# A change to a kernel

A Trainium2 kernel in Tile for eight cores. Each change is traced through the code before it is run; then its result is given, and at the end why.

## The inputs

From the reference program:

~~~python
D_MODEL = 1024
BATCH = 1
SEQ = 2048
DEPTH = 1
HG_HEADS = 8
HG_DK = 128
HG_DV = D_MODEL // HG_HEADS
HG_CHUNK = 64
RET_HEADS = 8
RET_DV = D_MODEL // RET_HEADS
RET_DK = RET_DV // 2
RET_CHUNK = 128
ROPE_BASE = 10000.0
EPS = 1e-6
HG_Q = HG_HEADS * HG_DK
HG_V = HG_HEADS * HG_DV
RET_Q = RET_HEADS * RET_DK
RET_V = RET_HEADS * RET_DV
SPLITS = [HG_Q, HG_Q, HG_V, HG_V, RET_Q, RET_Q, RET_V, RET_V, D_MODEL, D_MODEL]
D_IN = sum(SPLITS)
kernel_name = "hybrid_hgrn2_retention_gated_block"
_drawn_inputs = setup_float32
def setup_float32(seed: int = 0) -> dict:
    key = jax.random.key(0)
    ks = jax.random.split(key, 12)
    f32 = jnp.float32
    x = jax.random.normal(ks[0], (BATCH, SEQ, D_MODEL), f32)
    c = jax.random.normal(ks[1], (BATCH, D_MODEL), f32)
    norm_g = 1.0 + 0.05 * jax.random.normal(ks[2], (DEPTH, D_MODEL), f32)
    w_ada = 0.5 * D_MODEL ** -0.5 * jax.random.normal(ks[3], (DEPTH, D_MODEL, 3 * D_MODEL), f32)
    b_ada = 0.02 * jax.random.normal(ks[4], (DEPTH, 3 * D_MODEL), f32)
    w_in = D_MODEL ** -0.5 * jax.random.normal(ks[5], (DEPTH, D_MODEL, D_IN), f32)
    hg_lb_logits = 0.5 * jax.random.normal(ks[6], (DEPTH + 1, HG_Q), f32)
    hg_norm_g = 1.0 + 0.05 * jax.random.normal(ks[7], (DEPTH, HG_V), f32)
    ret_norm_g = 1.0 + 0.05 * jax.random.normal(ks[8], (DEPTH, RET_V), f32)
    w_out = D_MODEL ** -0.5 * jax.random.normal(ks[9], (DEPTH, D_MODEL, D_MODEL), f32)
    final_g = 1.0 + 0.05 * jax.random.normal(ks[10], (D_MODEL,), f32)
    return {"x": x, "c": c, "norm_g": norm_g, "w_ada": w_ada, "b_ada": b_ada,
            "w_in": w_in, "hg_lb_logits": hg_lb_logits, "hg_norm_g": hg_norm_g,
            "ret_norm_g": ret_norm_g, "w_out": w_out, "final_g": final_g}
def setup_float32(seed=0):
    import zlib
    import numpy as np
    out = dict(_drawn_inputs(seed))
    spreads = {}
    factors = {'norm_g': 4.096, 'b_ada': 3.833, 'hg_lb_logits': 8.0, 'hg_norm_g': 8.0, 'ret_norm_g': 8.0}
    for name, (base, spread) in spreads.items():
        noise = np.random.default_rng([zlib.crc32(name.encode()), seed]).standard_normal(out[name].shape)
        drawn = base * np.exp(spread * noise) if base else spread * noise
        out[name] = __import__('jax').numpy.asarray(drawn.astype(out[name].dtype))
    for name, factor in factors.items():
        out[name] = (out[name] * factor).astype(out[name].dtype)
    return out
def setup_inputs():
    return {k: jnp.asarray(v).astype(jnp.bfloat16) for k, v in setup_float32(0).items()}
~~~

## The kernel

This version passes the check below.

~~~python
import numpy as np
import ml_dtypes
import concourse.bass as bass
from concourse import mybir
BF = mybir.dt.bfloat16
F32 = mybir.dt.float32
U16 = mybir.dt.uint16
A = mybir.AluOpType
AF = mybir.ActivationFunctionType
D, L, P = 1024, 2048, 128
NB, CB = 4, 4
EPS = 1e-6
GROUP = [list(range(8))]
LEVELS = (1, 2, 4, 8, 16, 32, 64)
def input_shard_spec():
    return {"c": (None, ("core_a", "core_b", "hbm")), "w_ada": (None, ("core_a", "core_b", "hbm"), None)}
def _tables():
    pos = np.arange(L, dtype=np.float64)
    inv = 1.0 / (10000.0 ** np.linspace(0.0, 1.0, 32))
    ang = pos[:, None] * inv[None, :]
    cs = np.stack([np.cos(ang), np.sin(ang)])
    cs = cs.reshape(2, 16, P, 32).transpose(2, 0, 1, 3)
    rot = np.zeros((8, P, 2, 16, 2, 32))
    gam = np.zeros((8, P, 1), np.float32)
    i = np.arange(P, dtype=np.float64)
    for h in range(8):
        g = 1.0 - 2.0 ** (-5.0 - h)
        rot[h, :, :, :, 0, :] = cs * (g ** (i + 1))[:, None, None, None]
        rot[h, :, :, :, 1, :] = cs * (g ** -(i + 1) * 64.0 ** -0.5)[:, None, None, None]
        gam[h] = g ** 128
    s = np.arange(P)[:, None]
    masks = np.zeros((P, 7 * 64 + P + P), np.uint16)
    for li, c in enumerate(LEVELS):
        t = np.array([u for u in range(P) if (u // c) % 2 == 1])[None, :]
        masks[:, li * 64:(li + 1) * 64] = (s // (2 * c) == t // (2 * c)) & ((s // c) % 2 == 0)
    masks[:, 448:448 + P] = np.eye(P)
    masks[:, 448 + P:] = s <= np.arange(P)[None, :]
    return (rot.reshape(8, P, 2048).astype(ml_dtypes.bfloat16), gam, masks,
            np.eye(P).astype(ml_dtypes.bfloat16))
def kernel(tc, ins, outs):
    nc = tc.nc
    ET = mybir.EngineType
    with tc.manual_schedule(engines={ET.PE, ET.DVE, ET.Activation, ET.Pool, ET.SP}):
        _kernel(tc, nc, ins, outs[0])
def _kernel(tc, nc, ins, out):
    V, S, G, T = nc.vector, nc.scalar, nc.gpsimd, nc.tensor
    rot_np, gam_np, mask_np, eye_np = _tables()
    rot_d = nc.inline_tensor(rot_np, name="rot_tab")
    gam_d = nc.inline_tensor(gam_np, name="gam_tab")
    mask_d = nc.inline_tensor(mask_np, name="mask_tab")
    eye_d = nc.inline_tensor(eye_np, name="eye_tab")
    with tc.sbuf_pool(name="const", bufs=1) as cp, \
            tc.sbuf_pool(name="work", bufs=2) as wp, \
            tc.psum_pool(name="psum", bufs=2) as pp:
        def ptile(tag, shape=(P, 512), dt=F32, bufs=2):
            return pp.tile(list(shape), dt, tag=tag, name=tag, bufs=bufs)
        def const(name, shape, dt=BF):
            return cp.tile(list(shape), dt, name=name)
        eye = const("eye", [P, P])
        rows = const("rows", [42, P])
        xt = [const(f"xt{j}", [P, D]) for j in range(2)]
        wada = const("wada", [P, 3 * D])
        W = const("W", [P, 8, 1152])
        wout = const("wout", [P, 8, D])
        rot = const("rot", [P, 2, 16, 64])
        gam = const("gam", [P, 1], F32)
        masks = const("masks", [P, 704], U16)
        gnrm = const("gnrm", [P, 2, P])
        fing = const("fing", [P, D])
        mhalf = const("mhalf", [P, 16], F32)
        ones = const("ones", [P, P])
        warm = const("warm", [P, 512])
        mall = const("mall", [P, 8, 16], F32)
        gall = const("gall", [P, 8, 8], F32)
        hTp = [const(f"hTp{j}", [P, 2, 8, 8, 64]) for j in range(2)]
        hT = [hTp[b // 2][:, b % 2] for b in range(NB)]
        mrecv = [const(f"mrecv{j}", [P, 8, P]) for j in range(2)]
        orecv = [const(f"orecv{j}", [P, 8, D]) for j in range(2)]
        csl32 = const("csl32", [P, 3], F32)
        csl = const("csl", [P, 1])
        ccol = const("ccol", [P, 1])
        S.dma_start(out=ccol[:], in_=ins["c"].rearrange("o p -> p o"))
        V.memset(mhalf[:], -0.5)
        S.activation(csl32[:, 2:3], mhalf[:, 0:1], AF.Sigmoid)
        S.dma_start(out=wada[:, 0:2048], in_=ins["w_ada"][0, :, 0:2048])
        pid = nc.sync.partition_id()
        SP = nc.sync
        def load_x(j, h):
            SP.dma_start(out=xt[j][64 * h:64 * h + 64, :],
                         in_=ins["x"][0, bass.ds(pid * 64 + 512 * (2 * j + h), 64), :])
        wi = ins["w_in"][0].rearrange("(k p) n -> p k n", p=P)
        def loadw(dst, src, n):
            SP.dma_start(out=W[:, :, dst:dst + n], in_=wi[:, :, bass.ds(pid * n + src, n)])
        def hold(ap):
            V.memset(ap, 0.0)
        load_x(0, 0)
        load_x(0, 1)
        SP.dma_start(out=eye[:], in_=eye_d[:, :])
        loadw(128, 1024, 128)
        SP.dma_start(out=rows[0:24, :], in_=ins["b_ada"].rearrange("o (k p) -> (o k) p", p=P))
        SP.dma_start(out=rows[24:32, :], in_=ins["norm_g"].rearrange("o (k p) -> (o k) p", p=P))
        SP.dma_start(out=rows[32:34, :], in_=ins["hg_lb_logits"][:, bass.ds(pid * 128, 128)])
        SP.dma_start(out=rows[34:42, :], in_=ins["final_g"].rearrange("(k p) -> k p", p=P))
        loadw(0, 0, 128)
        loadw(256, 2048, 128)
        SP.dma_start(out=wada[:, 2048:3072], in_=ins["w_ada"][0, :, 2048:3072])
        V.memset(warm[:], 0.0)
        V.memset(ones[:], 1.0)
        def dummy(n):
            pw = ptile("st", bufs=1)
            for _ in range(n):
                T.matmul(pw[:], ones[:], warm[:], start=True, stop=True)
        dummy(8)
        S.activation(csl32[:, 0:1], ccol[:], AF.Sigmoid)
        V.tensor_tensor(csl[:], ccol[:], csl32[:, 0:1], A.mult)
        mpart = const("mpart", [P, 24], F32)
        amod = const("amod", [P, 24], F32)
        gate = const("gate", [P, D])
        snd = [const(f"snd{b}", [P, 8, 64]) for b in range(NB)]
        xsq = const("xsq", [P, D])
        xn = [const(f"xn{j}", [P, D]) for j in range(2)]
        xr = const("xr", [P, 8], F32)
        pt = ptile("tr", (P, 1024), BF, 1)
        cc_box = tc.collective(replica_groups=GROUP, sems=15, stream="all",
                               shared_outs=[mall[:], gall[:]] + hT + [t[:] for t in mrecv] + [t[:] for t in orecv])
        cc = cc_box.__enter__()
        def bcast(i, dst, src, pat, kw="repeat"):
            inc = cc.remote_dma_broadcast_einops(dst, src, remote_sem=cc.sems[i], **{kw: pat})
            cc.wait_inc(cc.sems[i], inc, acquire=[dst])
        RP, HP, AP_ = "R p f -> S p R f", "R p k f -> S p k R f", "R p S f -> S p R f"
        pm = ptile("proj")
        for n in range(16):
            T.matmul(pm[:, n:n + 1], wada[:, 128 * n:128 * n + 128], csl[:], start=True, stop=True)
        V.tensor_copy(mpart[:, 0:16], pm[:, 0:16])
        dummy(9)
        bcast(0, mall[:], mpart[:, 0:16], RP)
        def xnorm(j):
            S.activation(xsq[:, 0:640], xt[j][:, 0:640], AF.Square, accum_out=xr[:, 4 * j:4 * j + 1])
            V.tensor_tensor(xsq[:, 640:1024], xt[j][:, 640:1024], xt[j][:, 640:1024], A.mult)
            V.tensor_reduce(xr[:, 4 * j + 1:4 * j + 2], xsq[:, 640:1024], mybir.AxisListType.X, A.add)
        def xscale(j):
            G.tensor_tensor(xr[:, 4 * j + 2:4 * j + 3], xr[:, 4 * j:4 * j + 1], xr[:, 4 * j + 1:4 * j + 2], A.add)
            G.tensor_scalar(xr[:, 4 * j + 2:4 * j + 3], xr[:, 4 * j + 2:4 * j + 3], 1.0 / D, EPS, A.mult, A.add)
            G.tensor_tensor(xr[:, 4 * j + 3:4 * j + 4], xr[:, 4 * j + 2:4 * j + 3], mhalf[:, 0:1], A.pow)
        def xmul(j):
            for h in range(2):
                V.tensor_scalar(xn[j][:, 512 * h:512 * h + 512], xt[j][:, 512 * h:512 * h + 512], xr[:, 4 * j + 3:4 * j + 4], None, A.mult)
        def xtrans(j):
            res = []
            for g in range(2):
                px = ptile("lev", (P, 512), BF)
                for k in range(4):
                    T.transpose(px[:, 128 * k:128 * k + 128], xn[j][:, 512 * g + 128 * k:512 * g + 128 * k + 128], eye[:])
                res.append(px[:].rearrange("p (k h i) -> p k h i", k=4, h=2))
            return res
        cols = const("cols", [P, 42], F32)
        lb = const("lb", [P, 4], F32)
        xnorm(0)
        xscale(0)
        T.transpose(pt[:, 0:42], rows[:], eye[0:42, 0:42])
        V.tensor_copy(cols[:], pt[:, 0:42])
        xmul(0)
        px0 = xtrans(0)
        V.tensor_copy(snd[0][:, 0:4], px0[0][:, :, 0, :])
        bcast(1, hT[0][:, 0:4], snd[0][:, 0:4], HP)
        S.copy(snd[0][:, 4:8], px0[1][:, :, 0, :])
        bcast(2, hT[0][:, 4:8], snd[0][:, 4:8], HP)
        V.tensor_reduce(amod[:, 0:16], mall[:].rearrange("p r f -> p f r"), mybir.AxisListType.X, A.add)
        V.tensor_tensor(amod[:, 0:16], amod[:, 0:16], cols[:, 0:16], A.add)
        V.scalar_tensor_tensor(amod[:, 8:16], amod[:, 8:16], 1.0, cols[:, 24:32], A.add, A.mult)
        for g in range(2):
            S.copy(snd[1][:, 4 * g:4 * g + 4], px0[g][:, :, 1, :])
        hold(W[0:1, 0, 384:385])
        loadw(384, 4096, 64)
        loadw(448, 4608, 64)
        loadw(512, 5120, 128)
        load_x(1, 0)
        load_x(1, 1)
        SP.dma_start(out=masks[:], in_=mask_d[:, :])
        V.tensor_tensor(lb[:, 0:1], cols[:, 32:33], cols[:, 33:34], A.subtract)
        S.activation(lb[:, 1:2], lb[:, 0:1], AF.Sigmoid)
        S.activation(lb[:, 2:3], lb[:, 0:1], AF.Sigmoid, scale=-1.0)
        G.tensor_scalar(lb[:, 3:4], lb[:, 2:3], -1.0, None, A.mult)
        pmg = ptile("o")
        for n in range(8):
            T.matmul(pmg[:, n:n + 1], wada[:, 2048 + 128 * n:2176 + 128 * n], csl[:], start=True, stop=True)
        dummy(8)
        def half(c):
            return slice(64 * (c % 2), 64 * (c % 2) + 64)
        Rbs = [const(f"Rbs{i}", [P, CB, P]) for i in range(2)]
        kTp = const("kTp", [P, CB, P])
        G.memset(kTp[:], 0.0)
        for i in range(2):
            G.memset(Rbs[i][:], 0.0)
        Asb = [const(f"Asb{i}", [P, CB, P]) for i in range(2)]
        qkr = [const(f"qkr{i}", [P, 2, 2, 2, 64]) for i in range(2)]
        for i in range(2):
            G.memset(Asb[i][:], 0.0)
        ofin = [const(f"ofin{j}", [P, D]) for j in range(2)]
        pending = []
        hooks = {}
        def defer(n, fn):
            pending.append([n, fn])
        def tick():
            for it in pending:
                it[0] -= 1
            ready = [it for it in pending if it[0] <= 0]
            pending[:] = [it for it in pending if it[0] > 0]
            for _, fn in ready:
                fn()
        def flush():
            while pending:
                tick()
        st = [dict() for _ in range(NB)]
        def projT(b, col):
            ps = ptile("proj")
            o4 = ps[:].rearrange("p (r i c) -> p c r i", r=2, c=CB)
            for k in range(8):
                T.matmul(o4, W[:, k, col:col + 128],
                         hT[b][:, k].rearrange("p (c r) i -> p c r i", r=2), start=(k == 0), stop=(k == 7))
                if k == 3:
                    tick()
                    yield None
            tick()
            yield ps
        def projN(b, c, lo, hi):
            ps = ptile("proj")
            for k in range(8):
                T.matmul(ps[:, 0:hi - lo], hT[b][:, k].rearrange("p r i -> p (r i)")[:, 128 * c:128 * c + 128],
                         W[:, k, lo:hi], start=(k == 0), stop=(k == 7))
                if k == 3:
                    tick()
                    yield None
            tick()
            yield ps
        def gen_qf(b):
            d = st[b]
            for ps in projT(b, 128):
                if ps is None:
                    yield
            sg = wp.tile([P, 512], F32, name="sg", bufs=1)
            S.activation(sg[:], ps[:], AF.Sigmoid)
            d["f"] = f = wp.tile([P, P, CB], F32, name="f")
            d["kk"] = kk = wp.tile([P, P, CB], BF, name="kk")
            d["Tf"] = Tf = [f[:]]
            d["Tb"] = Tb = []
            G.tensor_scalar(f[:].rearrange("p t c -> p (t c)"), sg[:], lb[:, 2:3], lb[:, 1:2], A.mult, A.add)
            n = P
            for _ in range(7):
                n //= 2
                tf = wp.tile([P, n, CB], F32, name=f"tf{n}", bufs=(2 if n == 1 else 1))
                pr = Tf[-1].rearrange("p (n two) c -> p n two c", two=2)
                G.tensor_tensor(tf[:], pr[:, :, 0, :], pr[:, :, 1, :], A.mult)
                Tf.append(tf[:])
            defer(1, lambda: V.tensor_scalar(kk[:].rearrange("p t c -> p (t c)"), sg[:], lb[:, 3:4], lb[:, 2:3], A.mult, A.add))
            def tbcopy(i):
                def go():
                    tb = wp.tile([P, P >> i, CB], BF, name=f"tb{P >> i}")
                    S.copy(tb[:], Tf[i])
                    Tb.append(tb[:])
                return go
            for i in range(7):
                defer(2 + i, tbcopy(i))
            yield
            for ps in projT(b, 0):
                if ps is None:
                    yield
            sq = wp.tile([P, 512], BF, name="sq", bufs=1)
            S.activation(sq[:], ps[:], AF.Sigmoid)
            d["q"] = q = wp.tile([P, P, CB], BF, name="q")
            defer(1, lambda: V.tensor_tensor(q[:].rearrange("p t c -> p (t c)"), ps[:], sq[:], A.mult))
            yield
        def gen_v(b):
            d = st[b]
            d["vv"] = vv = wp.tile([P, CB, 384], BF, name="vv")
            m1 = wp.tile([P, CB, 2, 2, 32], BF, name="m1", bufs=1)
            m2 = wp.tile([P, CB, 2, 2, 32], BF, name="m2", bufs=1)
            qkr_ = qkr[b % 2]
            qk = vv[:, :, 128:256].rearrange("p c (a h d) -> p c a h d", a=2, h=2)
            def rotary(c0):
                cc = slice(c0, c0 + 2)
                for hh in range(2):
                    cs = [rot[:, w, CB * b + c0:CB * b + c0 + 2, :].rearrange("p c (a d) -> p c a d", a=2) for w in range(2)]
                    G.tensor_tensor(m1[:, cc, :, hh, :], qk[:, cc, :, hh, :], cs[0], A.mult)
                    G.tensor_tensor(m2[:, cc, :, hh, :], qk[:, cc, :, hh, :], cs[1], A.mult)
                rv_ = qkr_[:, c0 // 2].rearrange("p a c (h d) -> p c a h d", h=2)
                G.tensor_tensor(rv_[:, :, :, 0, :], m1[:, cc, :, 0, :], m2[:, cc, :, 1, :], A.subtract)
                G.tensor_tensor(rv_[:, :, :, 1, :], m1[:, cc, :, 1, :], m2[:, cc, :, 0, :], A.add)
            for c in range(CB):
                for ps in projN(b, c, 256, 640):
                    if ps is None:
                        yield
                S.copy(vv[:, c, :], ps[:, 0:384])
                if c % 2:
                    rotary(c - 1)
                yield
        def gen_g(b):
            d = st[b]
            sz = wp.tile([P, CB, 512], BF, name="sz", bufs=1)
            zz = wp.tile([P, CB, 256], BF, name="zz", bufs=1)
            d["gg"] = gg = wp.tile([P, CB, 256], BF, name="gg")
            def mult_z(c, ps):
                return lambda: V.tensor_tensor(zz[:, c, :], ps[:, 0:256], sz[:, c, 0:256], A.mult)
            def mult_g(c):
                cc = slice(c - 1, c + 1)
                return lambda: V.tensor_tensor(gg[:, cc], zz[:, cc], sz[:, cc, 256:512], A.mult)
            for c in range(CB):
                for ps in projN(b, c, 640, 1152):
                    if ps is None:
                        yield
                S.activation(sz[:, c, :], ps[:], AF.Sigmoid)
                defer(1, mult_z(c, ps))
                if c % 2:
                    cc = slice(c - 1, c + 1)
                    G.tensor_tensor(sz[:, cc, 256:512], sz[:, cc, 256:512],
                                    gnrm[:].rearrange("p a e -> p (a e)").unsqueeze(1).to_broadcast([P, 2, 256]), A.mult)
                    defer(3, mult_g(c))
                yield
        def gen_att(b):
            d = st[b]
            q, kk, Tf, Tb, vv = d["q"], d["kk"], d["Tf"], d["Tb"], d["vv"]
            qf = q[:].rearrange("p t c -> p (t c)")
            Ab = Asb[b % 2]
            qkr_ = qkr[b % 2]
            qT = wp.tile([P, 2, P], BF, name="qT", bufs=1)
            sc = wp.tile([P, CB, P], BF, name="sc", bufs=1)
            kt = wp.tile([P, CB, P], BF, name="kt", bufs=1)
            def ret_t():
                pq = ptile("tr", (P, 1024), BF, 1)
                for g in range(4):
                    T.transpose(pq[:, 128 * g:128 * g + 128], qkr_[:, g // 2, g % 2].rearrange("p c d -> p (c d)"), eye[:])
                pv = pq[:, 0:512].rearrange("p (n a t) -> p a n t", n=2, a=2)
                S.copy(qT[:], pv[:, 0])
                for c in range(2):
                    S.copy(kTp[half(c)].rearrange("p (n two) t -> p two n t", two=2)[:, c], pv[half(c), 1])
            def ret_s():
                pscr = ptile("lev")
                for c in range(CB):
                    T.matmul(pscr[:, 128 * c:128 * c + 128], kTp[:, c, :], qT[:, c // 2, :], start=True, stop=True)
                V.tensor_tensor(sc[:], pscr[:].rearrange("p (c t) -> p c t", c=CB),
                                masks[:, 576:704].unsqueeze(1).to_broadcast([P, CB, P]), A.mult)
            def ret_u():
                pst = ptile("st", bufs=1)
                for c in range(CB):
                    T.matmul(pst[half(c), 128 * c:128 * c + 128], qkr_[:, c // 2, 1, c % 2, :], vv[:, c, 256:384], start=True, stop=True)
                d["R"] = Rn = wp.tile([P, CB, P], F32, name="Rn")
                d["Rb"] = Rb = Rbs[b % 2]
                for c in range(CB):
                    prev = Rn[half(c), c - 1] if c else (st[b - 1]["R"][half(c), CB - 1] if b else None)
                    new = pst[half(c), 128 * c:128 * c + 128]
                    if prev is None:
                        V.tensor_copy(Rn[half(c + 1), 0], new)
                    else:
                        V.scalar_tensor_tensor(Rn[half(c + 1), c], prev, gam[half(c)], new, A.mult, A.add)
                for c in range(2):
                    S.activation(Rb[half(c + 1)].rearrange("p (n two) t -> p two n t", two=2)[:, c],
                                 Rn[half(c + 1)].rearrange("p (n two) t -> p two n t", two=2)[:, c], AF.Copy, scale=gam[half(c + 1)])
            def intra(lhs, vo):
                po = ptile("o")
                for c in range(CB):
                    T.matmul(po[:, 128 * c:128 * c + 128], lhs(c), vv[:, c, vo:vo + 128], start=(c == 0), stop=False,
                             skip_group_check=True)
                return po
            def inter(po, lhs, key):
                for c in range(CB):
                    if b or c:
                        T.matmul(po[:, 128 * c:128 * c + 128], lhs(c), d[key][:, c - 1] if c else st[b - 1][key][:, CB - 1],
                                 start=False, stop=(c == CB - 1), skip_group_check=True)
            def norms(a, po, step=CB):
                for c0 in range(0, CB, step):
                    cs = slice(c0, c0 + step)
                    for c in range(c0, c0 + step):
                        S.activation(junk[:], po[:, 128 * c:128 * c + 128], AF.Square, accum_out=ss[:, a, c:c + 1])
                    G.tensor_scalar(ss[:, a, cs], ss[:, a, cs], 1.0 / P, EPS, A.mult, A.add)
                    G.tensor_tensor(rs[:, a, cs], ss[:, a, cs], mhalf[:, 0:step], A.pow)
            def gated(a, po):
                for c in range(CB):
                    V.scalar_tensor_tensor(m_[:, a, c, :], po[:, 128 * c:128 * c + 128], rs[:, a, c:c + 1],
                                           d["gg"][:, c, 128 * a:128 * a + 128], A.mult, A.mult)
            ss = wp.tile([P, 2, CB], F32, name="ss")
            rs = wp.tile([P, 2, CB], F32, name="rs")
            junk = wp.tile([P, P], BF, name="junk")
            m_ = wp.tile([P, 2, CB, P], BF, name="m_")
            pd = ptile("lev")
            for c in range(CB):
                T.matmul(pd[:, 128 * c:128 * c + 128], kk[:, :, c], q[:, :, c], start=True, stop=True)
            V.tensor_tensor(qf, qf, Tb[0].rearrange("p t c -> p (t c)"), A.mult)
            V.copy_predicated(Ab[:], masks[:, 448:576].unsqueeze(1).to_broadcast([P, CB, P]),
                              pd[:].rearrange("p (c t) -> p c t", c=CB))
            yield 1
            if b:
                send_m(b - 1)
            for li, c2 in enumerate(LEVELS):
                qv = q[:].rearrange("p (n two w) c -> p n two w c", two=2, w=c2)
                kv = kk[:].rearrange("p (n two w) c -> p n two w c", two=2, w=c2)
                nb = 64 // c2
                pl_ = ptile("lev")
                for c in range(CB):
                    T.matmul(pl_[:, 64 * c:64 * c + 64].rearrange("p (n w) -> p n w", w=c2),
                             kk[:, :, c], qv[:, :, 1, :, c], start=True, stop=True)
                tbv = Tb[li].rearrange("p (n two) c -> p n two c", two=2)
                for dst, src in ((qv[:, :, 1], tbv[:, :, 0, :]), (kv[:, :, 0], tbv[:, :, 1, :])):
                    V.tensor_tensor(dst, dst, src.unsqueeze(2).to_broadcast([P, nb, c2, CB]), A.mult)
                Av = Ab[:].rearrange("p c (n two w) -> p c n two w", two=2, w=c2)
                if c2 == 64 or c2 == 1:
                    ov = Av[:, :, 0, 1, :] if c2 == 64 else Av[:, :, :, 1, 0]
                    V.copy_predicated(ov, masks[:, 64 * li:64 * li + 64].unsqueeze(1).to_broadcast([P, CB, 64]),
                                      pl_[:, 0:256].rearrange("p (c t) -> p c t", c=CB))
                else:
                    V.copy_predicated(
                        Av[:, :, :, 1, :],
                        masks[:, 64 * li:64 * li + 64].rearrange("p (n w) -> p n w", w=c2).unsqueeze(1).to_broadcast([P, CB, nb, c2]),
                        pl_[:, 0:256].rearrange("p (c n w) -> p c n w", c=CB, w=c2))
                yield 1
                if li == 2:
                    ret_t()
                    yield 0.5
                if li == 3:
                    ret_s()
                    yield 0.5
                if li == 4:
                    ret_u()
                    yield 1.5
                if li == 6:
                    poB = intra(lambda c: sc[:, c, :], 256)
                    inter(poB, lambda c: qT[:, c // 2, :], "Rb")
                    norms(1, poB)
                    yield 0.5
            pk = ptile("tr", (P, 1024), BF, 1)
            for c in range(CB):
                T.transpose(pk[:, 128 * c:128 * c + 128], kk[:, :, c], eye[:])
            S.copy(kt[:].rearrange("p c d -> p (c d)"), pk[:, 0:512])
            yield 1.5
            pst = ptile("st", bufs=1)
            for c in range(CB):
                T.matmul(pst[:, 128 * c:128 * c + 128], kt[:, c, :], vv[:, c, 0:128], start=True, stop=True)
            d["S"] = Sn = wp.tile([P, CB, P], F32, name="Sn")
            d["Sb"] = Sb = wp.tile([P, CB, P], BF, name="Sb")
            for c in range(CB - (b == NB - 1)):
                prev = Sn[:, c - 1] if c else (st[b - 1]["S"][:, CB - 1] if b else None)
                if prev is None:
                    V.tensor_copy(Sn[:, 0], pst[:, 0:128])
                else:
                    V.scalar_tensor_tensor(Sn[:, c], prev, Tf[7][:, 0, c:c + 1], pst[:, 128 * c:128 * c + 128], A.mult, A.add)
            S.copy(Sb[:, 0:CB - 1], Sn[:, 0:CB - 1])
            if b < NB - 1:
                S.copy(Sb[:, CB - 1], Sn[:, CB - 1])
            yield 1
            poA = intra(lambda c: Ab[:, c, :], 0)
            yield 1.5
            inter(poA, lambda c: q[:, :, c], "Sb")
            norms(0, poA, 2)
            if b == NB - 1:
                hooks["norms"]()
            yield 1
            if b == NB - 1:
                flush()
            gated(1, poB)
            yield 1.5
            for h in range(2):
                for c in (2 * h, 2 * h + 1):
                    V.scalar_tensor_tensor(m_[:, 0, c, :], poA[:, 128 * c:128 * c + 128], rs[:, 0, c:c + 1],
                                           d["gg"][:, c, 0:128], A.mult, A.mult)
                V.tensor_tensor(m_[:, 0, 2 * h:2 * h + 2], m_[:, 0, 2 * h:2 * h + 2], m_[:, 1, 2 * h:2 * h + 2], A.add)
            d["m_"] = m_
            if b == NB - 1:
                yield 1.5
                send_m(b)
        def send_m(b):
            m_ = st[b]["m_"]
            pmt = ptile("tr", (P, 1024), BF, 1)
            mT = wp.tile([P, 512], BF, name="mT")
            for c in range(CB):
                T.transpose(pmt[:, 128 * c:128 * c + 128], m_[:, 0, c, :], eye[:])
            S.copy(mT[:], pmt[:, 0:512])
            if b == NB - 1:
                hooks["trans"]()
            mdst = mrecv[b // 2][:, :, 64 * (b % 2):64 * (b % 2) + 64]
            bcast(7 + b, mdst, mT[:].rearrange("p (s f) -> p s f", s=8), AP_, "rearrange")
            if b == NB - 1:
                hooks["sent"]()
        def fin_state(blocks, sem):
            j = blocks[0] // 2
            lo, hi = 64 * (blocks[0] % 2), 64 * (blocks[-1] % 2) + 64
            return dict(j=j, lo=lo, hi=hi, blocks=blocks, sem=sem, of=ofin[j], orv=orecv[j][lo:hi],
                        fs=wp.tile([P, 4], F32, name="fs", bufs=3), py=[None, None])
        def fin_mm(F):
            j, hi = F["j"], F["hi"]
            for hh in range(2):
                F["py"][hh] = py = ptile("proj")
                T.matmul(py[0:hi], eye[:, 0:hi], xt[j][:, 512 * hh:512 * hh + 512], start=True, stop=False)
                for k in range(8):
                    T.matmul(py[0:hi], mrecv[j][:, k, 0:hi], wout[:, k, 512 * hh:512 * hh + 512], start=False, stop=(k == 7))
                    if k == 3:
                        tick()
                        yield None
                tick()
                yield hh
        def fin_sq(F, hh):
            lo, hi = F["lo"], F["hi"]
            junk = wp.tile([P, 512], BF, name="fj", bufs=1)
            S.activation(junk[lo:hi], F["py"][hh][lo:hi], AF.Square, accum_out=F["fs"][lo:hi, hh:hh + 1])
        def fin_rstd(F, E):
            lo, hi, fs = F["lo"], F["hi"], F["fs"]
            E.tensor_tensor(fs[lo:hi, 2:3], fs[lo:hi, 0:1], fs[lo:hi, 1:2], A.add)
            E.tensor_scalar(fs[lo:hi, 2:3], fs[lo:hi, 2:3], 1.0 / D, EPS, A.mult, A.add)
            G.tensor_tensor(fs[lo:hi, 3:4], fs[lo:hi, 2:3], mhalf[lo:hi, 0:1], A.pow)
        def fin_send(F):
            lo, hi, j = F["lo"], F["hi"], F["j"]
            bcast(F["sem"], F["orv"], F["of"][lo:hi], RP)
            for b in F["blocks"]:
                SP.dma_start(out=out[0, 512 * b:512 * b + 512, :].rearrange("(r i) d -> i r d", i=64),
                             in_=orecv[j][64 * (b % 2):64 * (b % 2) + 64, :, :])
        class FinT:
            def __init__(self, b):
                self.b, self.lo = b, 64 * (b % 2)
                self.of, self.orv = ofin[1][self.lo:self.lo + 64], orecv[1][self.lo:self.lo + 64]
                self.fs = wp.tile([P, 2], F32, name="fsT")
            def resid(self):
                lo = self.lo
                self.py = ptile("proj")
                for n in range(8):
                    T.matmul(self.py[:, 64 * n:64 * n + 64], xt[1][lo:lo + 64, 128 * n:128 * n + 128], eye[lo:lo + 64, lo:lo + 64],
                             start=(n == 0), stop=False, skip_group_check=True)
            def mm(self, n):
                for k in range(8):
                    T.matmul(self.py[:, 64 * n:64 * n + 64], wout[:, k, 128 * n:128 * n + 128],
                             mrecv[1][:, k, self.lo:self.lo + 64], start=False, stop=(k == 7), skip_group_check=True)
            def evict(self):
                self.sq = wp.tile([P, 8, 64], BF, name="sqT", bufs=1)
                self.yg = wp.tile([P, 8, 64], BF, name="ygT", bufs=1)
                S.activation(self.sq[:].rearrange("p n t -> p (n t)"), self.py[:], AF.Square)
                V.tensor_tensor(self.yg[:], self.py[:].rearrange("p (n t) -> p n t", n=8),
                                cols[:, 34:42].unsqueeze(2).to_broadcast([P, 8, 64]), A.mult)
            def rstd(self):
                ps = ptile("st", bufs=1)
                for n in range(8):
                    T.matmul(ps[self.lo:self.lo + 64, 0:1], self.sq[:, n, :], ones[:, 0:1], start=(n == 0), stop=(n == 7))
                V.tensor_scalar(self.fs[self.lo:self.lo + 64, 0:1], ps[self.lo:self.lo + 64, 0:1], 1.0 / D, EPS, A.mult, A.add)
                G.tensor_tensor(self.fs[self.lo:self.lo + 64, 1:2], self.fs[self.lo:self.lo + 64, 0:1], mhalf[self.lo:self.lo + 64, 0:1], A.pow)
            def trans(self):
                self.pt = ptile("tr", (P, 1024), BF, 1)
                for n in range(8):
                    T.transpose(self.pt[self.lo:self.lo + 64, 128 * n:128 * n + 128], self.yg[:, n, :], eye[:])
            def scale(self):
                V.tensor_scalar(self.of[:, 0:512], self.pt[self.lo:self.lo + 64, 0:512], self.fs[self.lo:self.lo + 64, 1:2], None, A.mult)
                S.activation(self.of[:, 512:1024], self.pt[self.lo:self.lo + 64, 512:1024], AF.Copy, scale=self.fs[self.lo:self.lo + 64, 1:2])
            def send(self, sem, lo=0, hi=D):
                bcast(sem, self.orv[:, :, lo:hi], self.of[:, lo:hi], RP)
            def store(self, lo=0, hi=D):
                SP.dma_start(out=out[0, 512 * self.b:512 * self.b + 512, lo:hi].rearrange("(r i) d -> i r d", i=64),
                             in_=self.orv[:, :, lo:hi])
        def gen_finT(F):
            F.resid()
            for n in range(8):
                F.mm(n)
                if n % 2:
                    tick()
                    yield
            F.evict()
            defer(2, F.rstd)
            defer(2, F.trans)
            defer(3, lambda: (F.scale(), F.send(12), F.store()))
        def gen_fin_early(blocks, sem):
            F = fin_state(blocks, sem)
            lo, hi, of = F["lo"], F["hi"], F["of"]
            yb = wp.tile([P, D], F32, name="yb", bufs=1)
            for hh in fin_mm(F):
                if hh is not None:
                    fin_sq(F, hh)
                    S.copy(yb[lo:hi, 512 * hh:512 * hh + 512], F["py"][hh][lo:hi])
                yield
            fin_rstd(F, G)
            def scale(hh):
                cs = slice(512 * hh, 512 * hh + 512)
                return lambda: S.activation(of[lo:hi, cs], yb[lo:hi, cs], AF.Copy, scale=F["fs"][lo:hi, 3:4])
            def finish():
                V.tensor_tensor(of[lo:hi], of[lo:hi], fing[lo:hi], A.mult)
                fin_send(F)
            defer(2, scale(0))
            defer(2, scale(1))
            defer(3, finish)
        def run(*gens):
            for g in gens:
                for _ in g:
                    pass
            flush()
        def chain(*gens):
            for g in gens:
                yield from g
        def merge(a, b, scale=1.0):
            acc = 0.5
            for w in a:
                acc += w * scale
                if acc < 1.0:
                    tick()
                while acc >= 1.0:
                    if next(b, tick) is tick:
                        tick()
                    acc -= 1.0
            for _ in b:
                pass
            flush()
        for k in range(8):
            if k % 3 == 2:
                S.activation(hT[0][:, k], hT[0][:, k], AF.Identity, bias=amod[:, k:k + 1], scale=amod[:, 8 + k:9 + k])
            else:
                V.tensor_scalar(hT[0][:, k], hT[0][:, k], amod[:, 8 + k:9 + k], amod[:, k:k + 1], A.mult, A.add)
        def affine(b):
            for k in range(8):
                V.tensor_scalar(snd[b][:, k, :], snd[b][:, k, :], amod[:, 8 + k:9 + k], amod[:, k:k + 1], A.mult, A.add)
            bcast(b + 2, hT[b], snd[b][:], HP)
        affine(1)
        hold(W[0:1, 0, 640:641])
        SP.dma_start(out=rot[:].rearrange("p a b c -> p (a b c)"), in_=rot_d[bass.ds(pid, 1), :, :].rearrange("o p f -> (o p) f"))
        SP.dma_start(out=gam[:], in_=gam_d[bass.ds(pid, 1), :, :].rearrange("o p f -> (o p) f"))
        loadw(640, 3072, 128)
        loadw(768, 6144, 128)
        loadw(896, 7168, 128)
        loadw(1024, 8192, 128)
        SP.dma_start(out=gnrm[:, 0, :], in_=ins["hg_norm_g"][:, bass.ds(pid * 128, 128)].to_broadcast([P, P]))
        SP.dma_start(out=gnrm[:, 1, :], in_=ins["ret_norm_g"][:, bass.ds(pid * 128, 128)].to_broadcast([P, P]))
        SP.dma_start(out=wout[:], in_=ins["w_out"][0].rearrange("(k p) n -> p k n", p=P))
        SP.dma_start(out=fing[:], in_=ins["final_g"].rearrange("(o n) -> o n", o=1).to_broadcast([P, D]))
        V.tensor_copy(mpart[:, 16:24], pmg[:, 0:8])
        bcast(6, gall[:], mpart[:, 16:24], RP)
        def gen_x1():
            yield
            yield
            yield
            xnorm(1)
            xscale(1)
            yield
            yield
            yield
            V.tensor_reduce(amod[:, 16:24], gall[:].rearrange("p r f -> p f r"), mybir.AxisListType.X, A.add)
            V.tensor_tensor(amod[:, 16:24], amod[:, 16:24], cols[:, 16:24], A.add)
            xmul(1)
            yield
            yield
            px1 = xtrans(1)
            for g in range(2):
                for h in range(2):
                    S.copy(snd[2 + h][:, 4 * g:4 * g + 4], px1[g][:, :, h, :])
            yield
            yield
            affine(2)
            affine(3)
        def gen_gate():
            yield
            dg = xsq[:].rearrange("p (k e) -> p k e", k=8)
            for k in range(8):
                V.tensor_scalar(dg[:, k], eye[:], amod[:, 16 + k:17 + k], None, A.mult)
            yield
            yield
            yield
            for h in range(2):
                pg = ptile("o")
                for k in range(4):
                    T.matmul(pg[:, 128 * k:128 * k + 128], ones[:], dg[:, 4 * h + k], start=True, stop=True)
                S.copy(gate[:, 512 * h:512 * h + 512], pg[:])
        def both(a, b):
            for _ in a:
                next(b, None)
                yield
            for _ in b:
                yield
        run(both(chain(gen_qf(0), gen_v(0)), gen_x1()))
        def gen_wout():
            for k in range(8):
                V.tensor_tensor(wout[:, k, :], wout[:, k, :], gate[:], A.mult)
                yield
                yield
        merge(gen_att(0), both(chain(gen_qf(1), gen_g(0), gen_v(1)), gen_gate()), 1.03)
        merge(gen_att(1), both(chain(gen_qf(2), gen_g(1), gen_v(2)), gen_wout()), 1.03)
        merge(gen_att(2), chain(gen_qf(3), gen_g(2), gen_fin_early([0, 1], 11), gen_v(3)), 1.25)
        F2, F3 = FinT(2), FinT(3)
        hooks["norms"] = lambda: dummy(12)
        hooks["trans"] = lambda: dummy(5)
        hooks["sent"] = lambda: None
        merge(gen_att(3), chain(gen_g(3), gen_finT(F2)), 0.9)
        F3.resid()
        for n in range(8):
            F3.mm(n)
        F3.evict()
        F3.rstd()
        F3.trans()
        F3.scale()
        for hh in range(2):
            F3.send(13 + hh, 512 * hh, 512 * hh + 512)
        for hh in range(2):
            F3.store(512 * hh, 512 * hh + 512)
        cc_box.__exit__(None, None, None)
~~~

## The check

Each version is built for the chip and then run in the instruction-level simulator with its race detector on. The run must end, and the outputs must be finite and agree with the reference within bounds. A version can fail by a data race, a semaphore race, a deadlock, NaN or inf, wrong values, a read of memory that it has not written, or a refusal by the build. The simulator fills memory that was never written with NaN and refuses most reads of bytes that still belong to an earlier tile. Tile gives a tile its slot at its first write; tiles of one tag take their slots in the order in which the code first writes them, while other ready work may be reordered; a deadlock over slots is found when the kernel is built. The race detector takes semaphore waits and drains, with what follows from them, as order. Queue order serves between TensorE's matmuls and transposes, except in the row-tile case below; on another engine it does not order a compute instruction's write after an earlier compute instruction's read, whatever the distance. It also counts as data races, when nothing orders them, two engines on one PSUM bank and 32-partition quadrant, reads included; two matmuls from different row tiles of one tiling mode into one bank and quadrant; and two Pool instructions in which different Q7 cores both read or both write the same 16 partitions, the cores being counted from each operand's start partition. A wait on an engine's compute instruction covers its earlier compute instructions. Most reads of SBUF or PSUM bytes last written under another tensor's name are refused, padding included.

## Change 1, to the kernel above

~~~diff
--- before.py
+++ after.py
@@ -198,7 +198,6 @@
             G.memset(Asb[i][:], 0.0)
         ofin = [const(f"ofin{j}", [P, D]) for j in range(2)]
         pending = []
-        hooks = {}
         def defer(n, fn):
             pending.append([n, fn])
         def tick():
@@ -305,6 +304,10 @@
                 cc = slice(c - 1, c + 1)
                 return lambda: V.tensor_tensor(gg[:, cc], zz[:, cc], sz[:, cc, 256:512], A.mult)
             for c in range(CB):
+                if b == NB - 1 and c == 3:
+                    flush()
+                    gated(b, 0)
+                    defer(2, lambda: trans_m(b, 0))
                 for ps in projN(b, c, 640, 1152):
                     if ps is None:
                         yield
@@ -318,7 +321,7 @@
                 yield
         def gen_att(b):
             d = st[b]
-            q, kk, Tf, Tb, vv = d["q"], d["kk"], d["Tf"], d["Tb"], d["vv"]
+            q, kk, Tf, Tb = d["q"], d["kk"], d["Tf"], d["Tb"]
             qf = q[:].rearrange("p t c -> p (t c)")
             Ab = Asb[b % 2]
             qkr_ = qkr[b % 2]
@@ -342,7 +345,7 @@
             def ret_u():
                 pst = ptile("st", bufs=1)
                 for c in range(CB):
-                    T.matmul(pst[half(c), 128 * c:128 * c + 128], qkr_[:, c // 2, 1, c % 2, :], vv[:, c, 256:384], start=True, stop=True)
+                    T.matmul(pst[half(c), 128 * c:128 * c + 128], qkr_[:, c // 2, 1, c % 2, :], d["vv"][:, c, 256:384], start=True, stop=True)
                 d["R"] = Rn = wp.tile([P, CB, P], F32, name="Rn")
                 d["Rb"] = Rb = Rbs[b % 2]
                 for c in range(CB):
@@ -358,7 +361,7 @@
             def intra(lhs, vo):
                 po = ptile("o")
                 for c in range(CB):
-                    T.matmul(po[:, 128 * c:128 * c + 128], lhs(c), vv[:, c, vo:vo + 128], start=(c == 0), stop=False,
+                    T.matmul(po[:, 128 * c:128 * c + 128], lhs(c), d["vv"][:, c, vo:vo + 128], start=(c == 0), stop=False,
                              skip_group_check=True)
                 return po
             def inter(po, lhs, key):
@@ -373,14 +376,10 @@
                         S.activation(junk[:], po[:, 128 * c:128 * c + 128], AF.Square, accum_out=ss[:, a, c:c + 1])
                     G.tensor_scalar(ss[:, a, cs], ss[:, a, cs], 1.0 / P, EPS, A.mult, A.add)
                     G.tensor_tensor(rs[:, a, cs], ss[:, a, cs], mhalf[:, 0:step], A.pow)
-            def gated(a, po):
-                for c in range(CB):
-                    V.scalar_tensor_tensor(m_[:, a, c, :], po[:, 128 * c:128 * c + 128], rs[:, a, c:c + 1],
-                                           d["gg"][:, c, 128 * a:128 * a + 128], A.mult, A.mult)
             ss = wp.tile([P, 2, CB], F32, name="ss")
-            rs = wp.tile([P, 2, CB], F32, name="rs")
+            d["rs"] = rs = wp.tile([P, 2, CB], F32, name="rs")
             junk = wp.tile([P, P], BF, name="junk")
-            m_ = wp.tile([P, 2, CB, P], BF, name="m_")
+            d["m_"] = wp.tile([P, 2, CB, P], BF, name="m_")
             pd = ptile("lev")
             for c in range(CB):
                 T.matmul(pd[:, 128 * c:128 * c + 128], kk[:, :, c], q[:, :, c], start=True, stop=True)
@@ -388,8 +387,6 @@
             V.copy_predicated(Ab[:], masks[:, 448:576].unsqueeze(1).to_broadcast([P, CB, P]),
                               pd[:].rearrange("p (c t) -> p c t", c=CB))
             yield 1
-            if b:
-                send_m(b - 1)
             for li, c2 in enumerate(LEVELS):
                 qv = q[:].rearrange("p (n two w) c -> p n two w c", two=2, w=c2)
                 kv = kk[:].rearrange("p (n two w) c -> p n two w c", two=2, w=c2)
@@ -412,28 +409,21 @@
                         masks[:, 64 * li:64 * li + 64].rearrange("p (n w) -> p n w", w=c2).unsqueeze(1).to_broadcast([P, CB, nb, c2]),
                         pl_[:, 0:256].rearrange("p (c n w) -> p c n w", c=CB, w=c2))
                 yield 1
-                if li == 2:
-                    ret_t()
-                    yield 0.5
-                if li == 3:
-                    ret_s()
-                    yield 0.5
-                if li == 4:
-                    ret_u()
-                    yield 1.5
-                if li == 6:
-                    poB = intra(lambda c: sc[:, c, :], 256)
-                    inter(poB, lambda c: qT[:, c // 2, :], "Rb")
-                    norms(1, poB)
-                    yield 0.5
+                if b and li < 3:
+                    if li < 2:
+                        gated(b - 1, li)
+                    else:
+                        send_m(b - 1)
             pk = ptile("tr", (P, 1024), BF, 1)
             for c in range(CB):
                 T.transpose(pk[:, 128 * c:128 * c + 128], kk[:, :, c], eye[:])
             S.copy(kt[:].rearrange("p c d -> p (c d)"), pk[:, 0:512])
-            yield 1.5
+            yield 1
+            ret_t()
+            yield 1
             pst = ptile("st", bufs=1)
             for c in range(CB):
-                T.matmul(pst[:, 128 * c:128 * c + 128], kt[:, c, :], vv[:, c, 0:128], start=True, stop=True)
+                T.matmul(pst[:, 128 * c:128 * c + 128], kt[:, c, :], d["vv"][:, c, 0:128], start=True, stop=True)
             d["S"] = Sn = wp.tile([P, CB, P], F32, name="Sn")
             d["Sb"] = Sb = wp.tile([P, CB, P], BF, name="Sb")
             for c in range(CB - (b == NB - 1)):
@@ -447,38 +437,41 @@
                 S.copy(Sb[:, CB - 1], Sn[:, CB - 1])
             yield 1
             poA = intra(lambda c: Ab[:, c, :], 0)
+            ret_s()
             yield 1.5
             inter(poA, lambda c: q[:, :, c], "Sb")
+            ret_u()
+            yield 1
             norms(0, poA, 2)
-            if b == NB - 1:
-                hooks["norms"]()
             yield 1
-            if b == NB - 1:
-                flush()
-            gated(1, poB)
-            yield 1.5
+            poB = intra(lambda c: sc[:, c, :], 256)
+            yield 0.5
+            inter(poB, lambda c: qT[:, c // 2, :], "Rb")
+            norms(1, poB, 2)
+            yield 1
+            d["po"] = (poA, poB)
+        def gated(b, h):
+            d = st[b]
+            m_ = d["m_"]
+            for a in range(2):
+                for c in (2 * h, 2 * h + 1):
+                    V.scalar_tensor_tensor(m_[:, a, c, :], d["po"][a][:, 128 * c:128 * c + 128], d["rs"][:, a, c:c + 1],
+                                           d["gg"][:, c, 128 * a:128 * a + 128], A.mult, A.mult)
+            V.tensor_tensor(m_[:, 0, 2 * h:2 * h + 2], m_[:, 0, 2 * h:2 * h + 2], m_[:, 1, 2 * h:2 * h + 2], A.add)
+        def trans_m(b, h):
+            d = st[b]
+            if h == 0:
+                d["pmt"] = ptile("tr", (P, 1024), BF, 1)
+                d["mT"] = wp.tile([P, 512], BF, name="mT")
+            for c in (2 * h, 2 * h + 1):
+                T.transpose(d["pmt"][:, 128 * c:128 * c + 128], d["m_"][:, 0, c, :], eye[:])
+            S.copy(d["mT"][:, 256 * h:256 * h + 256], d["pmt"][:, 256 * h:256 * h + 256])
+        def send_m(b):
             for h in range(2):
-                for c in (2 * h, 2 * h + 1):
-                    V.scalar_tensor_tensor(m_[:, 0, c, :], poA[:, 128 * c:128 * c + 128], rs[:, 0, c:c + 1],
-                                           d["gg"][:, c, 0:128], A.mult, A.mult)
-                V.tensor_tensor(m_[:, 0, 2 * h:2 * h + 2], m_[:, 0, 2 * h:2 * h + 2], m_[:, 1, 2 * h:2 * h + 2], A.add)
-            d["m_"] = m_
-            if b == NB - 1:
-                yield 1.5
-                send_m(b)
-        def send_m(b):
-            m_ = st[b]["m_"]
-            pmt = ptile("tr", (P, 1024), BF, 1)
-            mT = wp.tile([P, 512], BF, name="mT")
-            for c in range(CB):
-                T.transpose(pmt[:, 128 * c:128 * c + 128], m_[:, 0, c, :], eye[:])
-            S.copy(mT[:], pmt[:, 0:512])
-            if b == NB - 1:
-                hooks["trans"]()
+                if b < NB - 1 or h:
+                    trans_m(b, h)
             mdst = mrecv[b // 2][:, :, 64 * (b % 2):64 * (b % 2) + 64]
-            bcast(7 + b, mdst, mT[:].rearrange("p (s f) -> p s f", s=8), AP_, "rearrange")
-            if b == NB - 1:
-                hooks["sent"]()
+            bcast(7 + b, mdst, st[b]["mT"][:].rearrange("p (s f) -> p s f", s=8), AP_, "rearrange")
         def fin_state(blocks, sem):
             j = blocks[0] // 2
             lo, hi = 64 * (blocks[0] % 2), 64 * (blocks[-1] % 2) + 64
@@ -665,20 +658,21 @@
                 yield
             for _ in b:
                 yield
-        run(both(chain(gen_qf(0), gen_v(0)), gen_x1()))
+        run(gen_qf(0))
         def gen_wout():
             for k in range(8):
                 V.tensor_tensor(wout[:, k, :], wout[:, k, :], gate[:], A.mult)
                 yield
                 yield
-        merge(gen_att(0), both(chain(gen_qf(1), gen_g(0), gen_v(1)), gen_gate()), 1.03)
-        merge(gen_att(1), both(chain(gen_qf(2), gen_g(1), gen_v(2)), gen_wout()), 1.03)
-        merge(gen_att(2), chain(gen_qf(3), gen_g(2), gen_fin_early([0, 1], 11), gen_v(3)), 1.25)
+        merge(gen_att(0), both(chain(gen_v(0), gen_qf(1), gen_g(0)), chain(gen_x1(), gen_gate())), 1.25)
+        merge(gen_att(1), both(chain(gen_v(1), gen_qf(2), gen_g(1)), gen_wout()), 1.25)
+        merge(gen_att(2), chain(gen_v(2), gen_qf(3), gen_fin_early([0, 1], 11), gen_g(2)), 1.5)
         F2, F3 = FinT(2), FinT(3)
-        hooks["norms"] = lambda: dummy(12)
-        hooks["trans"] = lambda: dummy(5)
-        hooks["sent"] = lambda: None
-        merge(gen_att(3), chain(gen_g(3), gen_finT(F2)), 0.9)
+        merge(gen_att(3), chain(gen_v(3), gen_finT(F2), gen_g(3)), 1.1)
+        gated(3, 1)
+        dummy(8)
+        send_m(3)
+        dummy(6)
         F3.resid()
         for n in range(8):
             F3.mm(n)
~~~

### Trace

1. Hunks in order.
 - `hooks` goes.
 - `gen_g` gains, for block 3 at c=3, `flush()`, `gated(b, 0)` and a deferred `trans_m(b, 0)`.
 - `gen_att` reads `d["vv"]` late.
 - `rs` and `m_` become entries of `d`.
 - The inner `gated` goes, and `ret_t`, `ret_s`, `ret_u` and `poB` move behind the levels.
 - `gated(b-1, 0)`, `gated(b-1, 1)` and `send_m(b-1)` follow levels 0, 1, 2 of block b.
 - New outer `gated` and `trans_m` (tags "tr", "mT"); `send_m` splits in halves.
 - The drive loop runs `gen_v(b)` beside `gen_att(b)`, moves `gen_x1` into merge 0, and changes scales. After merge 3 come `gated(3,1)`, `dummy(8)`, `send_m(3)`, `dummy(6)`.

2. Names. `hooks` was used in `gen_att`, in `send_m` and in the three assignments near the end; all are deleted. `gated` and `trans_m` are closures of `_kernel`, called only after their definition. `rs`, `ss`, `junk` stay local for `norms`, which keeps using them.

3. Is `vv` written before it is read? `gen_v` takes 8 advances (two per chunk, the second after `S.copy` and the rotary). `gen_att` weights are 1 for the diagonal, seven 1s, then 1 (`pk`), 1 (`ret_t`), 1 (`pst`), 1.5, 1, 1, 0.5, 1: total 16. `merge` starts with acc 0.5. When `ret_t` is emitted, nine units have passed:
 - scale 1.25: 11.75, so 11 advances;
 - scale 1.5: 14;
 - scale 1.1: 10.4, so 10.
 All exceed 8, so `qkr` and `vv` of the block precede `ret_t`, `pst`, `ret_u` and both `intra` calls.

4. Is `d["po"]` set when `gen_g(3)` asks for it? Chain: `gen_v(3)` 8 advances, `gen_finT` 4, then `gen_g(3)` on advances 13–20. Chunk 3 begins on advance 19. `merge` allows 0.5 + 16·1.1 = 18.1, hence 18 advances, while `gen_att(3)` still yields. The next resume runs `d["po"] = (poA, poB)` and ends it. Advance 19 comes from the trailing `for _ in b`. The margin is one advance, and the rounding of 1.1 cannot use up the 0.9 remaining. `flush()` there is not inside a `tick`, and it emits `mult_g(1)`, so `gg[:, 0:2]` exists for `gated(3, 0)`.

5. Tail of block 3. `defer(2, ...)` fires at the second tick of `projN(3, 3)`, creating `pmt` and `mT` and copying half 0. The end of `merge` flushes `mult_z(3)` and `mult_g(3)`. Then `gated(3,1)` reads `gg[:, 2:4]`, and `send_m(3)` skips h=0 (`b < NB - 1 or h`) and does h=1. Columns 0–255 and 256–511 of `mT` are both written before `bcast`.

6. Tag "tr" has one buffer. Does another tile land between the two halves of `pmt`? `F2.trans` is deferred by 2 after advance 13 starts, and the `flush()` at advance 19 empties the list before `trans_m` is queued. `F3.trans` comes after `send_m(3)`. In blocks 0–2 both halves are adjacent; `pk` is read by `S.copy(kt...)` before `pq`, and `pq` by `qT`/`kTp` copies before the next `pmt`. No tile is left open across another. The half-0 copy and the half-1 transposes share a bank on ACT and PE; Tile serializes same-bank pairs of two engines.

7. Tag "st" has one buffer. Order in a block: S-state `pst`, read by the `Sn` updates; then the `ret_u` tile, read by the `Rn` updates; `F2.rstd` falls at about advance 14, after the `Sn` reads are emitted. Each tile's readers are emitted before the next first write.

8. Tag "o" has two buffers, and now `poA` and `poB` of block b both live into block b+1. `poA(b+1)` is written after level 6 of b+1, while `gated(b,0)` and `gated(b,1)` come after levels 0 and 1. The vector queue reaches them without needing any later PE work.

9. `gen_gate` also takes "o" in merge 0. `gen_x1` has 10 yields and `gen_gate` reaches `pg` after 4, so on advance 15. `poA(0)` is emitted after 11 units: 0.5 + 13.75 = 14.25, 14 advances. So `pg` h=0 and h=1 come after `poA(0)` and before `poB(0)`. Does this deadlock? `poA` holds one slot until `gated(0, ...)` in merge 1. `pg` h=0 takes the slot that `pmg` left after `V.tensor_copy(mpart[:, 16:24], ...)`; its only reader is the `S.copy` to `gate`, emitted at once; then h=1 needs one slot. Tile allocates from a free pool at first write, so h=1 takes the one that copy frees. `poB(0)` then follows the second copy. With strict rotation h=1 would want `poA`'s slot and PE would stop before block 1, closing a cycle; the free-pool description argues against that. This remains the weakest point.

10. Accumulation. `poA` has `intra` (start only at c=0), then other tiles' matmuls, then `inter`. A first matmul clears bits over its own bank and quadrants, as the Trainium skill's PSUM page states; `pscr`, `pg` and `proj` are other live tiles and so other banks. The partial sum survives.

11. State order. `ret_u` sets `d["Rb"]` before `inter(poB, ..., "Rb")`; `Sb` precedes `inter(poA)`. `st[b-1]["R"]` and `["Rb"]` exist, with `Rbs` alternating. `kTp`, `qT`, `sc` (one buffer) are read last by `poB(b)`, before block b+1 rewrites them.

12. Cross-core data. `send_m(1)` is emitted at four units of merge 2 (6 advances), `gen_fin_early` starts at advance 13: `mrecv[0]` is waited for first. `send_m(2)` comes at 4 advances of merge 3, `F2.mm` from advance 9. `affine(2)` and `affine(3)` run at advance 11 of merge 0, before `gen_qf(2)` in merge 1. `gate` is complete before `gen_wout` in merge 1. `F3.mm` follows `bcast(10)`. Each receive region is still written once on its own semaphore.

13. Other rings. `xtrans(1)` on advance 9 takes both "lev" slots, but `pd` and every `pl_` are consumed in the chunk that makes them, so none is held. The deferred `q` product after `gen_qf(3)` is emitted at the k=3 tick of the first `fin_mm`, before the second `py` wants a "proj" slot. `gg`, `m_`, `mT` and `vv` alternate over two buffers, with `gated(b)` and `send_m(b)` done early in merge b+1.

14. Values. `gated` multiplies both halves by `rs` and `gg` and adds them, chunks 0–1 then 2–3, as before. `norms(1, poB, 2)` is the same formula over two chunks at a time. No operand changes engine or memory.

15. Weighing: the order checks close with counted advances, the closest being advance 19 against 18. The riskiest new access is the second `pg` tile beside a live `poA`; it closes through `S.copy(gate[:, 512 * h:512 * h + 512], pg[:])` freeing its own slot. A rotation rule would make it a deadlock, which keeps some doubt. The forecast is a pass.

Verdict before the run: it passes the check (chance of passing: 76 in 100).

### Result

The version passed the check.

## Why change 1 passed

A near version read memory that it had not written, or went out of bounds:

~~~text
concourse.bass_interp.WorkerFailure: Worker process crashed during simulation: 1 (exit code 1), 2 (exit code 1), 3 (exit code 1), 4 (exit code 1), 5 (exit code 1), 6 (exit code 1), 7 (exit code 1), 8 (exit code 1)
Worker 1 raised RuntimeError: Attempt to read data for sbuf tensor amod_162 (id: 33) accessed memory that's uninitialized
(The other workers' errors are in this exception's `raised`, and on stderr.)
~~~

From that version to this one:

~~~diff
--- before.py
+++ after.py
@@ -665,5 +665,5 @@
                 yield
                 yield
-        merge(gen_att(0), both(both(chain(gen_v(0), gen_qf(1), gen_g(0)), gen_x1()), gen_gate()), 1.25)
+        merge(gen_att(0), both(chain(gen_v(0), gen_qf(1), gen_g(0)), chain(gen_x1(), gen_gate())), 1.25)
         merge(gen_att(1), both(chain(gen_v(1), gen_qf(2), gen_g(1)), gen_wout()), 1.25)
         merge(gen_att(2), chain(gen_v(2), gen_qf(3), gen_fin_early([0, 1], 11), gen_g(2)), 1.5)
~~~

The easiest place to break was the order of `gen_x1` and `gen_gate`. `gen_x1` writes `amod[:, 16:24]`; `gen_gate` reads `amod[:, 16 + k:17 + k]` to build `dg`. In the earlier kernel `run(both(chain(gen_qf(0), gen_v(0)), gen_x1()))` finished before `gen_gate` began. The change moves `gen_x1` into the first merge, so only `chain(gen_x1(), gen_gate())` keeps the order.

`both` steps each side once per advance. `gen_x1` has ten yields: its reduce into `amod[:, 16:24]` is emitted on advance 7 and its last work on advance 11. `gen_gate` therefore starts on advance 11 and reads on advance 12.

In the near version, `both(both(..., gen_x1()), gen_gate())` steps all three together, so `gen_gate` reads on advance 2, five advances before the write. The message names `amod_162` as uninitialized. It does not name the columns; likely they are 16 to 23, because columns 0 to 15 are written before the merge. The deciding rule comes from the code and the message: Tile takes a dependency from emitted order, so a read emitted before the first write waits for nothing.

The chain also keeps `xnorm(1)`, which fills `xsq` on advance 4, ahead of `dg`, which is a view of `xsq`. That clash alone was not run.

On a chip. No chip run of this version is shown, and a pass in the simulator leaves that open.

The trace in hindsight. The forecast was right. Step 9 came nearest to deciding it: "`gen_x1` has 10 yields and `gen_gate` reaches `pg` after 4" recounts correctly to advance 15. It used that count only for the "o" slots. No step tested who writes `amod[:, 16:24]` before `gen_gate` reads it, the point where the near version failed.

Step 11 has one false detail: `kTp` is read only by the `pscr` matmuls of `ret_s`, not by `poB(b)`. Those reads are emitted before `poB(b)`, so the conclusion of the step holds. The 16 units, the 18 advances before `gated(3, 0)` on the 19th, and the advances 9, 11 and 13 all recount.

The result settles step 9's open doubt: `pg` beside a live `poA` does not deadlock, so the build needed no strict rotation. That step rested on a reading of the allocator.

To carry over. When a change moves a generator into a group that is stepped in turn, count the advance at which each of its buffers is first written against the advance at which every other generator in the group first reads it. Also list what the removed sequential `run` had kept in order.
